# A change to a kernel

A Trainium2 kernel in raw Bass. Each change is traced through the code before it is run; then its result is given, and at the end why.

## The inputs

From the reference program:

~~~python
D_MODEL = 1024
BATCH = 1
SEQ = 1024
DEPTH = 1
DEC_BATCH = 8
DEC_SEQ = 4
PAST_LEN = 8192
PAGE_SIZE = 128
MIX_WIDTH = (3 * D_MODEL) // 2
GROUP_WIDTH = MIX_WIDTH // 3
RET_HEADS = 4
RET_DK = GROUP_WIDTH // RET_HEADS
RET_DV = GROUP_WIDTH // RET_HEADS
RET_CHUNK = 128
LRU_WIDTH = GROUP_WIDTH
LRU_BLOCKS = 8
LRU_BLOCK_W = LRU_WIDTH // LRU_BLOCKS
LRU_C = 8.0
CONV_W = 4
SWA_HEADS = 4
SWA_KV_HEADS = 2
SWA_GROUP = SWA_HEADS // SWA_KV_HEADS
SWA_HEAD_DIM = GROUP_WIDTH // SWA_HEADS
WINDOW = 128
NORM_EPS = 1e-6
NEG_INF = -1e30
SPLIT_SIZES = (RET_HEADS * RET_DK, RET_HEADS * RET_DK, RET_HEADS * RET_DV, RET_HEADS * RET_DV,
               LRU_WIDTH, LRU_WIDTH,
               SWA_HEADS * SWA_HEAD_DIM, SWA_KV_HEADS * SWA_HEAD_DIM, SWA_KV_HEADS * SWA_HEAD_DIM,
               SWA_HEADS * SWA_HEAD_DIM)
IN_WIDTH = sum(SPLIT_SIZES)
SPLIT_IDX = tuple(sum(SPLIT_SIZES[:i + 1]) for i in range(len(SPLIT_SIZES) - 1))
_drawn_inputs = setup_inputs
def setup_inputs(seed: int = 0) -> dict:
    key = jax.random.key(seed)
    ks = jax.random.split(key, 24)
    f32 = jnp.float32
    nrm = lambda k, shape: jax.random.normal(k, shape, dtype=f32)
    u = jax.random.uniform(ks[19], (DEPTH, LRU_WIDTH), dtype=f32, minval=0.9, maxval=0.999)
    p = jnp.power(u, 1.0 / LRU_C)
    lru_lambda = jnp.log(p) - jnp.log1p(-p)
    return {
        'x_prompt': nrm(ks[0], (BATCH, SEQ, D_MODEL)),
        'x_sample': nrm(ks[1], (DEC_BATCH, DEC_SEQ, D_MODEL)),
        'state_ret': 0.5 * nrm(ks[2], (DEPTH, DEC_BATCH, RET_HEADS, RET_DK, RET_DV)),
        'state_lru': 0.5 * nrm(ks[3], (DEPTH, DEC_BATCH, LRU_WIDTH)),
        'state_conv': nrm(ks[4], (DEPTH, DEC_BATCH, CONV_W - 1, LRU_WIDTH)),
        'cache_swa_k': nrm(ks[5], (DEPTH, DEC_BATCH, WINDOW, SWA_KV_HEADS, SWA_HEAD_DIM)),
        'cache_swa_v': nrm(ks[6], (DEPTH, DEC_BATCH, WINDOW, SWA_KV_HEADS, SWA_HEAD_DIM)),
        'norm_g': 1.0 + 0.02 * nrm(ks[7], (DEPTH, D_MODEL)),
        'w_in': nrm(ks[8], (DEPTH, D_MODEL, IN_WIDTH)) * D_MODEL ** -0.5,
        'w_out': nrm(ks[9], (DEPTH, MIX_WIDTH, D_MODEL)) * MIX_WIDTH ** -0.5,
        'ret_norm_g': 1.0 + 0.02 * nrm(ks[10], (DEPTH, RET_HEADS * RET_DV)),
        'conv_w': nrm(ks[11], (DEPTH, CONV_W, LRU_WIDTH)) * CONV_W ** -0.5,
        'conv_b': 0.02 * nrm(ks[12], (DEPTH, LRU_WIDTH)),
        'w_rgate': nrm(ks[13], (DEPTH, LRU_BLOCKS, LRU_BLOCK_W, LRU_BLOCK_W)) * LRU_BLOCK_W ** -0.5,
        'b_rgate': 0.02 * nrm(ks[14], (DEPTH, LRU_WIDTH)),
        'w_igate': nrm(ks[15], (DEPTH, LRU_BLOCKS, LRU_BLOCK_W, LRU_BLOCK_W)) * LRU_BLOCK_W ** -0.5,
        'b_igate': 0.02 * nrm(ks[16], (DEPTH, LRU_WIDTH)),
        'lru_lambda': lru_lambda,
        'q_norm_g': 1.0 + 0.02 * nrm(ks[17], (DEPTH, SWA_HEAD_DIM)),
        'k_norm_g': 1.0 + 0.02 * nrm(ks[18], (DEPTH, SWA_HEAD_DIM)),
        'attn_sinks': nrm(ks[20], (DEPTH, SWA_HEADS)),
    }
def setup_inputs(seed=0):
    import zlib
    import numpy as np
    out = dict(_drawn_inputs(seed))
    spreads = {}
    factors = {'ret_norm_g': 23.288,
     'b_rgate': 8.0,
     'b_igate': 7.087,
     'q_norm_g': 49.637,
     'k_norm_g': 9.03,
     'attn_sinks': 64.0}
    for name, (base, spread) in spreads.items():
        noise = np.random.default_rng([zlib.crc32(name.encode()), seed]).standard_normal(out[name].shape)
        drawn = base * np.exp(spread * noise) if base else spread * noise
        out[name] = __import__('jax').numpy.asarray(drawn.astype(out[name].dtype))
    for name, factor in factors.items():
        out[name] = (out[name] * factor).astype(out[name].dtype)
    return out
~~~

## The kernel

This version passes the check below. Parts that the changes do not touch are left out, as marked.

~~~python
from contextlib import ExitStack
import numpy as np
import concourse.bass as bass
from concourse import mybir
F32 = mybir.dt.float32
F32R = mybir.dt.float32r
ALU = mybir.AluOpType
ACT = mybir.ActivationFunctionType
AX = mybir.AxisListType
P = 128
D = 1024
SEQ = 1024
DB, DS = 8, 4
NS = DB * DS
TOK = SEQ + NS
NT = SEQ // P
KD = D // P
GW = 512
H = 4
DH = GW // H
KM = 3 * GW // P
W_IN = 9 * GW
PIECES = 4
UNIT = 256
NU = W_IN // UNIT
CH = TOK // 3
# ... lines 27 to 32 left out
XS = 4
AKEYS = WINDOW + NS
UNITS = [("v", 0), ("qk", 0), ("v", 1), ("qk", 1), ("qk", 2), ("qk", 3), ("gB", 0), ("gB", 1),
         ("xb", 0), ("xb", 1), ("gC", 0), ("gC", 1), ("kvC", 0), ("qC", 0), ("kvC", 1), ("qC", 1),
         ("gA", 0), ("gA", 1)]
# ... lines 38 to 43 stand in the diff
    kind, i = UNITS[u]
# ... lines 45 to 50 stand in the diff
N_CR = 1316
C_BIAS, C_BIASS = 0, 1024
N_CC = C_BIASS + 2 * AKEYS
def layer(nc, io):
    gammas = [float(1.0 - 2.0 ** (-5.0 - h)) for h in range(H)]
    with ExitStack() as ctx:
        def sb(name, shape, dt=F32, scope=ctx):
            return scope.enter_context(nc.sbuf_tensor(name, shape, dt))
        def sem(name):
            return ctx.enter_context(nc.semaphore(name))
        big = sb("big", [P, 25088], F32R)
        h_hi = big[:, 0:KD * TOK].rearrange("p (k n) -> p k n", k=KD)
        h_lo = big[:, KD * TOK:2 * KD * TOK].rearrange("p (k n) -> p k n", k=KD)
        w_base = 2 * KD * TOK
        wsz = KD * UNIT
# ... lines 66 to 75 stand in the diff
        ones = sb("ones", [P, P])
        par = sb("par", [P, N_PAR])
# ... lines 78 to 84 stand in the diff
        sp_t = sb("sp_t", [P, 8, H])
        flat = mixed[:, 0:2 * H, :].rearrange("p a n -> p (a n)")
        x_in = [flat[:, i * D:(i + 1) * D] for i in range(XS)]
        g_row = flat[:, XS * D:(XS + 1) * D]
        x_sq = flat[:, (XS + 1) * D:(XS + 2) * D]
        qk = [mixed[:, 2 * H + 2 * (h % 2):2 * H + 2 * (h % 2) + 2, :] for h in range(H)]
        with ExitStack() as r:
# ... lines 92 to 99 left out
            S = sb("S", [P, 2, P], scope=r)
# ... lines 101 to 112 left out
        with ExitStack() as r:
            kT = sb("kT", [P, 2, TOK], scope=r)
            v_c = sb("v_c", [P, 2, NT + 1, DH], scope=r)
            cc = sb("cc", [P, N_CC], scope=r)
            qn = sb("qn", [P, 2, 2 * DH], scope=r)
            kn = sb("kn", [P, 2, DH], scope=r)
            qT = sb("qT", [P, 2, 2 * P], scope=r)
            pr = sb("pr", [P, 2, 2, 2 * P], scope=r)
# ... lines 121 to 139 stand in the diff
            lru_set xb_set tails_turned tails_copied
            k_ss k_pow kn_set kT_done kT_set q_ss q_pow qn_half qn_set qT_done qT_set
# ... lines 142 to 148 stand in the diff
            return stat[:, i:i + n]
        block = ctx.enter_context(nc.Block())
        def tile_rows(t):
            return P if t < NT else NS
        def chunk_cols(c):
            return slice(c * P, c * P + tile_rows(c))
        n_stores = {}
        @block.sync
        def _(sp):
            def store(dst, src, name):
                sp.dma_start(dst, src).then_inc(S_[name], 16)
                n_stores[name] = n_stores.get(name, 0) + 16
            def load_w(u):
                if u > 0:
                    sp.wait_ge(S_["w_hi_set"], PIECES * u)
                    sp.wait_ge(S_["w_lo_set"], PIECES * u)
                sp.dma_start(raw[:], io["w_units"][u]).then_inc(S_["raw_in"], 16)
# ... lines 166 to 217 left out
            for half in range(2):
                if half:
                    sp.wait_ge(S_["sav_done"], 1)
                    sp.dma_start(cache[:], io["cache_k"][:, :, 1].rearrange("b w d -> w b d")).then_inc(
                        S_["kcache_in"], 16)
                for t in (NT - 1, NT):
                    n9 = 9 * half + t
                    sp.wait_ge(S_["kn_set"], n9 + 1)
# ... lines 226 to 229 left out
                    for b in range(DB):
                        rows = slice(b * DS, (b + 1) * DS)
                        store(io["s_k"][b, WINDOW - DS:WINDOW, half], kn[rows, n9 % 2, :], "stored_kv")
                        store(io["s_v"][b, WINDOW - DS:WINDOW, half], v_c[rows, half, t, :], "stored_kv")
                load_w(15 + 2 * half)
                sp.wait_ge(S_["kc_turned"], 2 * half + 2)
                sp.dma_start(cache[:], io["cache_v"][:, :, half].rearrange("b w d -> w b d")).then_inc(
                    S_["vcache_in"], 16)
                if half == 0:
# ... lines 239 to 252 stand in the diff
                sp.wait_ge(S_["y_set"], 2 * t + 2)
                if t < NT:
                    store(io["y_prompt"][t * P:(t + 1) * P, :], y_out[:, t % 2, :], f"stored_y{t % 2}")
                else:
                    store(io["y_sample"], y_out[0:NS, t % 2, :], f"stored_y{t % 2}")
                if t + 2 <= NT:
                    sp.dma_start(x_res[0:tile_rows(t + 2), t % 2, :], x_rows(t + 2)).then_inc(
                        S_[f"x_again{t % 2}"], 16)
            for name, n in n_stores.items():
                sp.wait_ge(S_[name], n)
# ... lines 263 to 283 left out
        def _(pe):
            def three_pass(out, a_hi, a_lo, b_hi, b_lo, first, last):
# ... lines 286 to 291 stand in the diff
                if half == 0:
                    if j == 0:
                        pe.wait_ge(S_["w_lo_set"], PIECES * (u + 1))
                        pe.wait_ge(S_["w_hi_set"], PIECES * (u + 1))
                    if g >= 3:
                        name, n = freed(*GROUPS[g - 3])
                        pe.wait_ge(S_[name], n)
                for k in range(4 * half, 4 * half + 4):
                    if UNITS[u][0] in TOKEN_MAJOR:
# ... lines 301 to 306 stand in the diff
                        mt, c = j // 3, j % 3
                        cols = slice(c * CH, (c + 1) * CH)
                        w = [w_part(u % 2, i)[:, k * UNIT + mt * P:k * UNIT + (mt + 1) * P] for i in range(2)]
                        mm = three_pass(bank[:, 0:CH], w[0], w[1], h_hi[:, k, cols], h_lo[:, k, cols],
                                        k == 0, k == KD - 1)
                if half == 1:
                    mm.then_inc(S_["proj_done"], 1)
            def turn_x(t):
                n = tile_rows(t)
                pe.wait_ge(S_["x_scaled"], t + 1)
                for q in range(2):
                    bank = bb[2 * (t % 2) + q]
                    if t >= 2:
                        pe.wait_ge(S_["h_lo_set"], 2 * (t - 2) + q + 1)
                    for i in range(4):
                        k = 4 * q + i
                        mm = pe.transpose(bank[:, i * P:i * P + n], x_in[t % XS][0:n, k * P:(k + 1) * P],
                                          ident[0:n, 0:n])
                    mm.then_inc(S_["x_turned_b" if q else "x_turned_a"], 1)
            def ret_one(m):
                hd, c = divmod(m, 9)
                n, cols = tile_rows(c), chunk_cols(c)
# ... lines 329 to 339 left out
            def ret_two(m):
# ... lines 341 to 350 left out
                if c < NT:
                    mm = pe.matmul(o[:, 0:DH], sT[:, m % 2, :], v, start=True, stop=(c == 0))
                    if c > 0:
                        pe.wait_ge(S_["s_set"], m)
                        mm = pe.matmul(o[:, 0:DH], q_dec[:, m % 2, :], S[:, hd % 2, :], start=False, stop=True)
                else:
                    pe.wait_ge(S_["s0_in"], 16 * (hd + 1))
                    mm = pe.matmul(o[:, 0:NS], v, sT[0:n, m % 2, 0:n], start=True, stop=False,
                                   skip_group_check=True)
                    for b in range(DB):
                        cols = slice(b * DS, (b + 1) * DS)
                        mm = pe.matmul(o[:, cols], s0[:, b, :], q_dec[:, m % 2, cols], start=False,
# ... lines 363 to 369 left out
                if c < NT:
                    mm = pe.matmul(bb[3][:, 0:DH], k_dec[:, m % 2, :], v, start=True, stop=True)
# ... lines 372 to 441 left out
            def att_scores(half, t):
                n8 = 8 * half + t
                pe.wait_ge(S_["qT_set"], 9 * half + t + 1)
                if n8 > 0:
                    pe.wait_ge(S_["biased"], n8)
                for g in range(2):
                    lo = P if t == 0 else 0
                    mm = pe.matmul(bb[1][:, g * 2 * P + lo:(g + 1) * 2 * P],
                                   qT[:, (9 * half + t) % 2, g * P:(g + 1) * P],
                                   kT[:, half, (t - 1) * P + lo:(t + 1) * P], start=(g == 0), stop=True,
                                   skip_group_check=True)
                mm.then_inc(S_["sc_done"], 1)
            def att_turn(half, t):
                n8 = 8 * half + t
                pe.wait_ge(S_["pr_set"], n8 + 1)
                if n8 > 0:
                    pe.wait_ge(S_["pT_set"], n8)
                for kt in range(1 if t == 0 else 0, 2):
                    for g in range(2):
                        mm = pe.transpose(bb[2][:, (kt * 2 + g) * P:(kt * 2 + g + 1) * P],
                                          pr[:, n8 % 2, g, kt * P:(kt + 1) * P], ident[:])
                mm.then_inc(S_["pT_done"], 1)
            def att_values(half, t):
                n8 = 8 * half + t
                pe.wait_ge(S_["pT_set"], n8 + 1)
                if n8 > 0:
                    pe.wait_ge(S_["mix_c"], n8)
                for kt in range(1 if t == 0 else 0, 2):
                    mm = pe.matmul(bb[3][:, 0:2 * P], v_c[:, half, t - 1 + kt, :],
                                   pT[:, n8 % 2, kt * 2 * P:(kt + 1) * 2 * P], start=(kt == 0 or t == 0),
                                   stop=(kt == 1))
                mm.then_inc(S_["av_done"], 1)
            def cache_turn(half, q):
# ... lines 475 to 481 left out
                for i in range(4):
                    mm = pe.transpose(bb[4][:, i * P:(i + 1) * P], cache[:, 4 * q + i, :], ident[:])
# ... lines 484 to 486 left out
            def samp_scores(half):
# ... lines 488 to 493 left out
                mm = pe.matmul(bb[4][0:NS, 2 * NS:4 * NS], kT[:, half, SEQ:TOK], q, start=False, stop=True,
                               skip_group_check=True)
                mm.then_inc(S_["ssT_done"], 1)
            def samp_turn(half):
                pe.wait_ge(S_["ssT_set"], half + 1)
                pe.transpose(bb[4][0:64, 0:P], kcT[:, 0, 0:64], ident[:])
                pe.transpose(bb[4][0:64, P:P + NS], kcT[0:NS, 0, 64:128], ident[0:NS, 0:NS]).then_inc(
                    S_["ss_done"], 1)
            def samp_pturn(half):
# ... lines 503 to 506 left out
                pe.transpose(bb[4][0:NS, 64:128], pn, ident[0:64, 0:64]).then_inc(S_["spT_done"], 1)
            def samp_values(half):
                pe.wait_ge(S_["spT_set"], half + 1)
                pe.wait_ge(S_["vcache_in"], 16 * (half + 1))
                pe.matmul(bb[4][:, 0:64], v_c[0:NS, half, NT, :], kcT[0:NS, 4, 64:128], start=True, stop=False,
                          skip_group_check=True)
                for b in range(DB):
                    mm = pe.matmul(bb[4][:, 8 * b:8 * b + 8], cache[:, b, :], kcT[:, 4, 8 * b:8 * b + 8],
                                   start=False, stop=(b == DB - 1), skip_group_check=True)
                mm.then_inc(S_["sav_done"], 1)
# ... lines 517 to 528 stand in the diff
                    samp_scores(half)
                if s == 24:
# ... lines 531 to 535 left out
            def side(u, s):
# ... lines 537 to 554 left out
                if UNITS[u][0] == "qC" and s == 1:
                    turn_k(9 * UNITS[u][1] + NT)
# ... lines 557 to 559 left out
            for u in range(NU):
                for j in range(n_groups(u)):
# ... lines 562 to 593 stand in the diff
                act.wait_ge(S_["raw_in"], 16 * (u + 1))
                if u >= 2:
                    act.wait_ge(S_["proj_done"], FIRST_GROUP[u - 1])
                cols = slice(piece * wsz // PIECES, (piece + 1) * wsz // PIECES)
                act.activation(w_part(u % 2, 0)[:, cols], raw[:, cols], ACT.Copy).then_inc(S_["w_hi_set"], 1)
            def x_stat(t):
                n = tile_rows(t)
                act.wait_ge(S_[f"x_tile{t % XS}"], 16 * (t // XS + 1))
                if t > 0:
                    act.wait_ge(S_["x_ss"], t)
                act.activation(x_sq[0:n, :], x_in[t % XS][0:n, :], ACT.Square,
                               accum_out=stat[0:n, t % XS:t % XS + 1]).then_inc(S_["x_ss"], 1)
            def x_hi(t):
                n = tile_rows(t)
                for q in range(2):
                    act.wait_ge(S_["x_turned_b" if q else "x_turned_a"], t + 1)
# ... lines 610 to 615 stand in the diff
                act.wait_ge(S_["proj_done"], g + 1)
                bank = pb[g % 3]
                mt, c = j // 3, j % 3
                cols = slice(c * CH, (c + 1) * CH)
# ... lines 620 to 690 left out
            def k_stat(u, j):
# ... lines 692 to 701 left out
                bank = pb[g % 3]
# ... lines 703 to 732 left out
            def att_exp(half, t):
                n8 = 8 * half + t
                act.wait_ge(S_["mx_set"], n8 + 1)
                lo = P if t == 0 else 0
                c = 32 + 8 * (n8 % 2)
                for g in range(2):
                    act.activation(pr[:, n8 % 2, g, lo:], pr[:, n8 % 2, g, lo:], ACT.Exp,
                                   bias=stat[:, c + g:c + g + 1],
                                   accum_out=stat[:, c + 4 + g:c + 5 + g]).then_inc(S_["ex_set"], 1)
                act.activation(stat[:, c + 2:c + 4], stat[:, c + 2:c + 4], ACT.Exp).then_inc(S_["ex_set"], 1)
            def att_pcopy(half, t):
                n8 = 8 * half + t
                act.wait_ge(S_["pT_done"], n8 + 1)
                if n8 >= 2:
                    act.wait_ge(S_["av_done"], n8 - 1)
                lo = 2 * P if t == 0 else 0
                act.activation(pT[:, n8 % 2, lo:], bb[2][:, lo:], ACT.Copy).then_inc(S_["pT_set"], 1)
            def cache_copy(half, q):
                act.wait_ge(S_["kc_turned"], 2 * half + q + 1)
                act.activation(kcT[:, 4 * q:4 * q + 4, :], bb[4][:, :].rearrange("p (b n) -> p b n", b=4),
                               ACT.Copy).then_inc(S_["kc_copied"], 1)
            def samp_copy(half):
                act.wait_ge(S_["ssT_done"], half + 1)
                act.activation(kcT[:, 0, 0:64], bb[4][:, 0:64], ACT.Copy).then_inc(S_["ssT_part"], 1)
                act.activation(kcT[0:NS, 0, 64:128], bb[4][0:NS, 64:128], ACT.Copy).then_inc(S_["ssT_set"], 1)
# ... lines 758 to 763 left out
            def samp_pcopy(half):
                act.wait_ge(S_["spT_done"], half + 1)
# ... lines 766 to 777 stand in the diff
                    samp_copy(half)
# ... lines 779 to 782 left out
            def side(u, s):
                if s in W_AT and u + 1 < NU:
                    w_hi(u + 1, W_AT.index(s))
                if (u, s) == (1, 4):
# ... lines 787 to 794 stand in the diff
                    act.wait_ge(S_["o_ms"], RET_UNIT[u] + 1)
# ... lines 796 to 800 left out
                if UNITS[u][0] == "kvC" and s % 2 == 1 and s >= 3:
                    k_copy(9 * UNITS[u][1] + (s - 3) // 2)
                if UNITS[u][0] == "qC" and s == 1:
                    k_copy(9 * UNITS[u][1] + NT)
                if att_slot(u, s):
                    att_side(*att_slot(u, s))
# ... lines 807 to 828 stand in the diff
                act.activation(sp_t[:, 0, :], par[:, PAR["lam"]:PAR["lam"] + H], ACT.Abs).then_inc(
# ... lines 830 to 839 left out
            for u in range(NU):
                for j in range(n_groups(u)):
                    if u == 0:
                        if j + 3 <= NT:
                            x_stat(j + 3)
# ... lines 845 to 850 stand in the diff
                        q_stat(u, j)
# ... lines 852 to 861 stand in the diff
            def link(ins):
                count[0] += 1
                ins.then_inc(S_["chain_v"], 1)
                dve.wait_ge(S_["chain_v"], count[0])
            def w_low(u, piece):
                dve.wait_ge(S_["w_hi_set"], PIECES * u + piece + 1)
                cols = slice(piece * wsz // PIECES, (piece + 1) * wsz // PIECES)
                dve.tensor_tensor(w_part(u % 2, 1)[:, cols], raw[:, cols], w_part(u % 2, 0)[:, cols].bitcast(F32),
                                  ALU.subtract).then_inc(S_["w_lo_set"], 1)
            def x_scale(t):
                n = tile_rows(t)
                dve.wait_ge(S_["x_pow"], t + 1)
                if t == 0:
                    dve.wait_ge(S_["norm_in"], 32)
                dve.scalar_tensor_tensor(out=x_in[t % XS][0:n, :], in0=x_in[t % XS][0:n, :],
                                         scalar=stat[0:n, 52 + t % XS:53 + t % XS], in1=g_row[0:n, :],
                                         op0=ALU.mult, op1=ALU.mult).then_inc(S_["x_scaled"], 1)
            def x_lo(t):
                n = tile_rows(t)
                for q in range(2):
                    dve.wait_ge(S_["h_hi_set"], 2 * t + q + 1)
                    dve.tensor_tensor(h_lo[:, 4 * q:4 * q + 4, chunk_cols(t)],
# ... lines 884 to 889 stand in the diff
                dve.wait_ge(S_["scores_done"], m + 1)
# ... lines 891 to 906 left out
            def ret_state(m):
# ... lines 908 to 914 left out
                elif c < NT:
                    ins = dve.scalar_tensor_tensor(out=S[:, hd % 2, :], in0=S[:, hd % 2, :],
# ... lines 917 to 921 left out
            def samp_state(hd, q):
                part = s0[:, 4 * q:4 * q + 4, :].rearrange("p b e -> p (b e)")
# ... lines 924 to 959 left out
            def conv(f):
# ... lines 961 to 975 left out
                for j in range(1, CONV):
                    dve.scalar_tensor_tensor(out=out_p, in0=xb[:, i, j:j + SEQ], scalar=w[j], in1=out_p,
                                             op0=ALU.mult, op1=ALU.add)
                    last = dve.scalar_tensor_tensor(out=out_s, in0=samp[:, :, j:j + DS], scalar=w[j], in1=out_s,
# ... lines 980 to 1010 left out
            def k_norm(u, j):
# ... lines 1012 to 1015 left out
                dve.wait_ge(S_["k_ss"], 2 * n9 + 2)
# ... lines 1017 to 1023 left out
            def q_norm(u, j):
# ... lines 1025 to 1030 left out
                for i in range(2):
                    c = 24 + 2 * (n9 % 2) + i
                    ins = dve.scalar_tensor_tensor(out=qn[0:n, n9 % 2, i * DH:(i + 1) * DH],
                                                   in0=pb[g % 3][0:n, i * DH:(i + 1) * DH],
# ... lines 1035 to 1049 stand in the diff
                c = 32 + 8 * (n8 % 2)
                dve.wait_ge(S_["sc_done"], n8 + 1)
                if n8 == 0:
                    dve.wait_ge(S_["cc_in"], 16)
                if n8 >= 2:
                    dve.wait_ge(S_["pT_done"], n8 - 1)
                bias = cc[:, C_BIAS + half * 512:C_BIAS + (half + 1) * 512].rearrange("p (g n) -> p g n", g=2)
                ins = dve.scalar_tensor_tensor(out=pr[:, n8 % 2, :, lo:],
                                               in0=bb[1][:, :].rearrange("p (g n) -> p g n", g=2)[:, :, lo:],
                                               scalar=SCALE, in1=bias[:, :, lo:], op0=ALU.mult, op1=ALU.add)
                ins.then_inc(S_["biased"], 1)
                dve.wait_ge(S_["biased"], n8 + 1)
                sink = par[:, PAR["sink"] + 2 * half:PAR["sink"] + 2 * half + 2]
                link(dve.tensor_reduce(stat[:, c:c + 2], pr[:, n8 % 2, :, lo:], AX.X, ALU.max))
                link(dve.tensor_tensor(stat[:, c:c + 2], stat[:, c:c + 2], sink, ALU.max))
                link(dve.tensor_scalar(stat[:, c:c + 2], stat[:, c:c + 2], -1.0, None, ALU.mult))
                dve.tensor_tensor(stat[:, c + 2:c + 4], stat[:, c:c + 2], sink, ALU.add).then_inc(
                    S_["mx_set"], 1)
            def att_probs(half, t):
                n8 = 8 * half + t
                lo = P if t == 0 else 0
                c = 32 + 8 * (n8 % 2)
                dve.wait_ge(S_["ex_set"], 3 * n8 + 3)
                link(dve.tensor_tensor(stat[:, c + 4:c + 6], stat[:, c + 4:c + 6], stat[:, c + 2:c + 4], ALU.add))
                link(dve.reciprocal(stat[:, c + 4:c + 6], stat[:, c + 4:c + 6]))
                for g in range(2):
                    ins = dve.tensor_scalar(pr[:, n8 % 2, g, lo:], pr[:, n8 % 2, g, lo:],
                                            stat[:, c + 4 + g:c + 5 + g], None, ALU.mult)
                ins.then_inc(S_["pr_set"], 1)
# ... lines 1079 to 1084 left out
            def samp_max(half):
# ... lines 1086 to 1094 left out
                dve.tensor_tensor(stat[0:64, 49:50], stat[0:64, 48:49], sink, ALU.add).then_inc(S_["smx_set"], 1)
# ... lines 1096 to 1101 left out
            def samp_mix(half):
                dve.wait_ge(S_["sav_done"], half + 1)
                for g in range(2):
                    m = mixed[:, 2 * H + 2 * half + g, SEQ:TOK].rearrange("p (b i) -> p b i", b=DB)
                    o = bb[4][:, 0:64].rearrange("p (b g i) -> p b g i", b=DB, g=2)[:, :, g, :]
# ... lines 1107 to 1116 stand in the diff
                    samp_max(half)
# ... lines 1118 to 1121 left out
            def side(u, s):
# ... lines 1123 to 1132 left out
                if u == 1 and s == 3:
                    dve.wait_ge(S_["st_turned"], 1)
                    dve.tensor_copy(st_T[:].rearrange("p f n -> p (f n)"), bb[4][:, 0:H * NS]).then_inc(
                        S_["st_copied"], 1)
                if (u, s) == (1, 6):
# ... lines 1138 to 1145 stand in the diff
                    lru_m2(LRU_AT["m2"][u, s])
                if (u, s) in LRU_AT["scan"]:
# ... lines 1148 to 1150 left out
            for u in range(NU):
# ... lines 1152 to 1159 left out
                for j in range(n_groups(u)):
                    if u == 0:
                        if j + 3 <= NT:
                            x_scale(j + 3)
# ... lines 1164 to 1169 stand in the diff
                        q_norm(u, j)
                    if UNITS[u][0] == "gA":
                        e = 6 * UNITS[u][1] + j
                        dve.wait_ge(S_["act_freed"], freed(u, j)[1])
                        row, cols = e // 3, slice((e % 3) * CH, (e % 3 + 1) * CH)
# ... lines 1175 to 1193 stand in the diff
            count = [0]
            def link(ins):
                count[0] += 1
                ins.then_inc(S_["chain_p"], 1)
                pool.wait_ge(S_["chain_p"], count[0])
# ... lines 1199 to 1202 left out
            def ret_qdec(m):
# ... lines 1204 to 1207 left out
                if c == 0:
                    pool.wait_ge(S_["act_freed"], freed(UNITS.index(("qk", hd)), 5)[1])
# ... lines 1210 to 1213 left out
                pool.tensor_tensor(q_dec[:, m % 2, 0:n], qk[hd][:, 0, chunk_cols(c)], dec, ALU.mult).then_inc(
# ... lines 1215 to 1273 left out
    rows = [(b, g, s) for b in range(DB) for g in range(2) for s in range(DS)]
    for half in range(2):
# ... lines 1276 to 1307 left out
    for half in range(2):
# ... lines 1309 to 1335 left out
    io = {k: nc.dram_tensor(k, v.shape, F32, kind="ExternalInput").ap() for k, v in arrays.items()}
    for name, shape in OUTS.items():
        io[name] = nc.dram_tensor(f"out_{name}", shape, F32, kind="ExternalOutput").ap()
# ... lines 1339 to 1341 left out
~~~

## The check

Each version is built for the chip and then run in the instruction-level simulator with its race detector on. The run must end, and the outputs must be finite and agree with the reference within bounds. A version can fail by a data race, a semaphore race, a deadlock, NaN or inf, wrong values, a read of memory that it has not written, or a refusal by the build. The simulator fills memory that was never written with NaN and refuses most reads of bytes that still belong to an earlier tile.

## Change 1, to the kernel above

~~~diff
--- before.py
+++ after.py
@@ -38,6 +38,7 @@
 TOKEN_MAJOR = ("v", "kvC", "qC")
 def n_groups(u):
     return NT + 1 if UNITS[u][0] in TOKEN_MAJOR else 6
+FOLDS = [u for u in range(NU) if UNITS[u][0] in TOKEN_MAJOR]
 FIRST_GROUP = [sum(n_groups(v) for v in range(u)) for u in range(NU + 1)]
 GROUPS = [(u, j) for u in range(NU) for j in range(n_groups(u))]
 def freed(u, j):
@@ -45,6 +46,8 @@
     if kind in ("kvC", "qC"):
         return "kn_set" if kind == "kvC" else "qn_set", 9 * i + j + 1
     return "act_freed", sum(UNITS[v][0] not in ("kvC", "qC") for v, _ in GROUPS[:FIRST_GROUP[u] + j + 1])
+K_ORDER = [*range(H, KM), *range(H)]
+M_ROWS = (slice(H, KM), slice(0, H))
 PAR = {"ret_g": 0, "conv_w": 4, "conv_b": 20, "b_r": 24, "b_i": 28, "lam": 32, "sink": 36, "sink_s": 40}
 N_PAR = 42
 C_MASK, C_QDEC, C_KDEC, C_MASKS, C_QDECS, C_VSEL = 0, 512, 1024, 1028, 1156, 1284
@@ -66,10 +69,11 @@
         def w_part(slot, part):
             a = w_base + (2 * slot + part) * wsz
             return big[:, a:a + wsz]
-        def wo_part(k, part):
-            a = w_base + 2 * D * k if k < 2 else (k - 2) * 2 * D if k < KM - 2 else \
-                w_base + 2 * wsz + (k - KM + 2) * 2 * D
+        def wo_part(i, part):
+            a = w_base + 2 * D * i if i < 2 else (i - 2) * 2 * D if i < KM - 2 else \
+                w_base + 2 * wsz + (i - KM + 2) * 2 * D
             return big[:, a + part * D:a + (part + 1) * D]
+        h_samp = sb("h_samp", [P, KD, 2 * NS], F32R)
         mixed = sb("mixed", [P, 3 * H, TOK])
         raw = sb("raw", [P, wsz])
         ident = sb("ident", [P, P])
@@ -78,7 +82,6 @@
         gain = sb("gain", [P, 2, DH])
         st_T = sb("st_T", [P, H, NS])
         tails = sb("tails", [P, H, 36])
-        tail_rows = sb("tail_rows", [36, GW])
         stat = sb("stat", [P, 64])
         neghalf = sb("neghalf", [P, NS])
         junk = sb("junk", [P, UNIT])
@@ -121,19 +124,25 @@
             pT = sb("pT", [P, 2, 4 * P], scope=r)
             cache = sb("cache", [P, DB, DH], scope=r)
             kcT = sb("kcT", [P, DB, P], scope=r)
+            tail_rows = sb("tail_rows", [36, GW], scope=r)
         with ExitStack() as r:
             gate_tmp = sb("gate_tmp", [P, 2, CH], scope=r)
-            m_hi = sb("m_hi", [P, 2, KM, P], F32R, scope=r)
-            m_lo = sb("m_lo", [P, 2, KM, P], F32R, scope=r)
+            m_parts = sb("m_parts", [P, 2, 2 * KM * P], F32R, scope=r)
+            m_hi = m_parts[:, :, 0:KM * P].rearrange("p s (k n) -> p s k n", k=KM)
+            m_lo = m_parts[:, :, KM * P:].rearrange("p s (k n) -> p s k n", k=KM)
+            m_samp = m_parts[:, NT % 2, 0:KM * 2 * NS].rearrange("p (k n) -> p k n", k=KM)
             x_res = sb("x_res", [P, 2, D], scope=r)
             y_out = sb("y_out", [P, 2, D], scope=r)
         pb = [ctx.enter_context(nc.psum_tensor(f"proj{i}", [P, 512], F32)) for i in range(3)]
         bb = [ctx.enter_context(nc.psum_tensor(f"branch{i}", [P, 512], F32)) for i in range(5)]
+        y_banks = [(bb[0], bb[1]), (bb[2], bb[3]), (pb[0], pb[1])]
+        ys_banks = (bb[4], pb[2])
+        wo_raw = [raw[:, 0:D], raw[:, D:2 * D], y_out[:, 0, :], y_out[:, 1, :]]
         names = """norm_in const_in cr_in wg_in cc_in x_tile0 x_tile1 x_tile2 x_tile3 raw_in s0_in kcache_in vcache_in
-            x_again0 x_again1 wo_in0 wo_in1
+            x_again0 x_again1 wo_in0 wo_in1 wo_in2 wo_in3
             stored_cache stored_ret stored_tails stored_kv stored_y0 stored_y1
-            ones_set x_ss x_pow x_scaled x_turned_a x_turned_b h_hi_set h_lo_set
-            w_hi_set w_lo_set proj_done act_freed
+            ones_set x_ss x_pow x_scaled x_turned_a x_turned_b h_hi_set h_lo_set hs_hi_set hs_lo_set
+            w_hi_set w_lo_set proj_done act_freed fold_set folded
             scores_done kturn_done masked kdec_set qdec_set vsel_set o_done kv_done kv2_done s_set s2_set
             o_ss o_pow o_ms o_root o_set oT_done mix_a
             st_turned st_copied lam_exp decay_set conv_set gates_done gates_read exp_set m2_set m_set
@@ -142,7 +151,7 @@
             sc_done biased mx_set ex_set pr_set pT_done pT_set av_done mix_c
             kc_turned kc_copied ssT_done ssT_part ssT_set ss_done smx_set sex_set spr_set spT_done
             spT_part spT_set sav_done smix_half smix_c
-            mix_g m_hi_set m_lo_set y_done y_set
+            mix_g m_hi_set m_lo_set y_done y_set ys_done ys_part ys_copied
             chain_v chain_a chain_p""".split()
         S_ = {n: sem(n) for n in names}
         def stat_col(i, n=1):
@@ -239,14 +248,14 @@
                     load_w(16)
             sp.wait_ge(S_["w_hi_set"], PIECES * NU)
             sp.wait_ge(S_["w_lo_set"], PIECES * NU)
-            for k in range(KM):
-                if k >= 2:
-                    sp.wait_ge(S_["w_hi_set"], PIECES * NU + k - 1)
-                    sp.wait_ge(S_["w_lo_set"], PIECES * NU + k - 1)
-                sp.dma_start(raw[:, (k % 2) * D:(k % 2 + 1) * D], io["w_out"][k * P:(k + 1) * P, :]).then_inc(
-                    S_[f"wo_in{k % 2}"], 16)
-                if k == 1:
+            for i, k in enumerate(K_ORDER):
+                if i >= 4:
+                    sp.wait_ge(S_["w_hi_set"], PIECES * NU + i - 3)
+                    sp.wait_ge(S_["w_lo_set"], PIECES * NU + i - 3)
+                if i == 2:
                     sp.wait_ge(S_["m_hi_set"], 1)
+                sp.dma_start(wo_raw[i % 4], io["w_out"][k * P:(k + 1) * P, :]).then_inc(S_[f"wo_in{i % 4}"], 16)
+                if i == 3:
                     for t in range(2):
                         sp.dma_start(x_res[:, t, :], x_rows(t)).then_inc(S_[f"x_again{t}"], 16)
             for t in range(NT + 1):
@@ -286,6 +295,13 @@
                 pe.matmul(out, a_lo, b_hi, start=first, stop=False)
                 pe.matmul(out, a_hi, b_lo, start=False, stop=False)
                 return pe.matmul(out, a_hi, b_hi, start=False, stop=last)
+            def sample_pass(out, a, b_hi, b_lo, first, last):
+                if first:
+                    pe.matmul(out[0:2 * NS, :], a, b_hi, start=True, stop=False)
+                mm = pe.matmul(out[0:NS, :], a[:, 0:NS], b_lo, start=False, stop=False)
+                if not first:
+                    mm = pe.matmul(out[0:2 * NS, :], a, b_hi, start=False, stop=last)
+                return mm
             def group_half(u, j, half):
                 g = FIRST_GROUP[u] + j
                 bank = pb[g % 3]
@@ -301,6 +317,9 @@
                         n = tile_rows(j)
                         cols = chunk_cols(j)
                         w = [w_part(u % 2, i)[:, k * UNIT:(k + 1) * UNIT] for i in range(2)]
+                        if j == NT:
+                            mm = sample_pass(bank[:, 0:UNIT], h_samp[:, k, :], w[0], w[1], k == 0, k == KD - 1)
+                            continue
                         mm = three_pass(bank[0:n, 0:UNIT], h_hi[:, k, cols], h_lo[:, k, cols], w[0], w[1],
                                         k == 0, k == KD - 1)
                     else:
@@ -517,12 +536,12 @@
             def att_side(half, s):
                 if s % 2 == 1 and 0 <= (s - 3) // 2 <= NT and s >= 3:
                     att_q(9 * half + (s - 3) // 2)
-                if s % 2 == 0 and 0 <= (s - 4) // 2 < NT:
-                    att_scores(half, (s - 4) // 2)
-                if s % 2 == 0 and 0 <= (s - 8) // 2 < NT:
-                    att_turn(half, (s - 8) // 2)
-                if s % 2 == 1 and 0 <= (s - 11) // 2 < NT:
-                    att_values(half, (s - 11) // 2)
+                if s % 2 == 1 and 0 <= (s - 5) // 2 < NT:
+                    att_scores(half, (s - 5) // 2)
+                if s % 2 == 0 and 0 <= (s - 10) // 2 < NT:
+                    att_turn(half, (s - 10) // 2)
+                if s % 2 == 0 and 0 <= (s - 12) // 2 < NT:
+                    att_values(half, (s - 12) // 2)
                 if s in (18, 19):
                     cache_turn(half, s - 18)
                 if s == 22:
@@ -562,32 +581,53 @@
                     if u == 0:
                         pe.wait_ge(S_["h_hi_set"], 2 * j + 2)
                         pe.wait_ge(S_["h_lo_set"], 2 * j + 2)
+                        if j == NT:
+                            pe.wait_ge(S_["hs_hi_set"], 2)
+                            pe.wait_ge(S_["hs_lo_set"], 2)
                     for half in range(2):
                         group_half(u, j, half)
                         if u == 0 and half == 0 and j + 2 <= NT:
                             turn_x(j + 2)
                         side(u, 2 * j + half)
-            def out_tile(t, k):
-                n = tile_rows(t)
-                if k == 0:
-                    pe.wait_ge(S_["m_lo_set"], t + 1)
-                    pe.wait_ge(S_["m_hi_set"], t + 1)
-                    if t >= 2:
-                        pe.wait_ge(S_["y_set"], 2 * t - 2)
+            def out_tile(t, i):
+                k = K_ORDER[i]
+                if i == 0 or k == 0:
+                    pe.wait_ge(S_["m_lo_set"], 2 * t + (1 if i == 0 else 2))
+                    pe.wait_ge(S_["m_hi_set"], 2 * t + (1 if i == 0 else 2))
+                if i == 0 and t == 2:
+                    name, c = freed(NU - 1, 5)
+                    pe.wait_ge(S_[name], c)
+                if i == 0 and t >= 3:
+                    pe.wait_ge(S_["y_set"], 2 * t - 4)
                 for q in range(2):
                     cols = slice(q * 512, (q + 1) * 512)
-                    mm = three_pass(bb[2 * (t % 2) + q][0:n, :], m_hi[:, t % 2, k, 0:n], m_lo[:, t % 2, k, 0:n],
-                                    wo_part(k, 0)[:, cols], wo_part(k, 1)[:, cols], k == 0, k == KM - 1)
-                    if k == KM - 1:
+                    out = y_banks[t % 3][q][:, :]
+                    if t == NT:
+                        mm = pe.matmul(out[0:2 * NS, :], m_samp[:, k, :], wo_part(i, 0)[:, cols],
+                                       start=(i == 0), stop=(i == KM - 1))
+                    else:
+                        mm = three_pass(out, m_hi[:, t % 2, k, :], m_lo[:, t % 2, k, :],
+                                        wo_part(i, 0)[:, cols], wo_part(i, 1)[:, cols], i == 0, i == KM - 1)
+                    if i == KM - 1:
+                        mm.then_inc(S_["ys_done" if t == NT else "y_done"], 1)
+            LEAD = KM - 3
+            for i in range(KM):
+                pe.wait_ge(S_["w_hi_set"], PIECES * NU + i + 1)
+                pe.wait_ge(S_["w_lo_set"], PIECES * NU + i + 1)
+                out_tile(0, i)
+                if i < LEAD:
+                    out_tile(1, i)
+            for i in range(LEAD, KM):
+                out_tile(1, i)
+            for t in range(2, NT + 1):
+                for i in range(KM):
+                    out_tile(t, i)
+            for i in range(KM):
+                for q in range(2):
+                    mm = pe.matmul(ys_banks[q][0:NS, :], m_samp[:, K_ORDER[i], 0:NS],
+                                   wo_part(i, 1)[:, q * 512:(q + 1) * 512], start=(i == 0), stop=(i == KM - 1))
+                    if i == KM - 1:
                         mm.then_inc(S_["y_done"], 1)
-            for k in range(KM):
-                pe.wait_ge(S_["w_hi_set"], PIECES * NU + k + 1)
-                pe.wait_ge(S_["w_lo_set"], PIECES * NU + k + 1)
-                out_tile(0, k)
-                out_tile(1, k)
-            for t in range(2, NT + 1):
-                for k in range(KM):
-                    out_tile(t, k)
         @block.scalar
         def _(act):
             def w_hi(u, piece):
@@ -610,6 +650,19 @@
                     act.activation(h_hi[:, 4 * q:4 * q + 4, chunk_cols(t)],
                                    bb[2 * (t % 2) + q][:, :].rearrange("p (k n) -> p k n", k=4)[:, :, 0:n],
                                    ACT.Copy).then_inc(S_["h_hi_set"], 1)
+                    if t == NT:
+                        act.activation(h_samp[:, 4 * q:4 * q + 4, 0:NS],
+                                       bb[2 * (t % 2) + q][:, :].rearrange("p (k n) -> p k n", k=4)[:, :, 0:n],
+                                       ACT.Copy).then_inc(S_["hs_hi_set"], 1)
+            def fold_copy(u):
+                g, f = FIRST_GROUP[u] + NT, FOLDS.index(u)
+                act.wait_ge(S_["proj_done"], g + 1)
+                if UNITS[u][0] == "kvC":
+                    act.wait_ge(S_["k_ss"], 2 * (9 * UNITS[u][1] + NT))
+                if UNITS[u][0] == "qC":
+                    act.wait_ge(S_["q_ss"], 2 * (9 * UNITS[u][1] + NT))
+                act.activation(junk[0:NS, :], pb[g % 3][NS:2 * NS, 0:UNIT], ACT.Copy).then_inc(S_["fold_set"], 1)
+                act.wait_ge(S_["folded"], f + 1)
             def evacuate(u, j):
                 kind, i = UNITS[u]
                 g = FIRST_GROUP[u] + j
@@ -766,12 +819,12 @@
                 act.activation(kcT[:, 4, 0:64], bb[4][:, 0:64], ACT.Copy).then_inc(S_["spT_part"], 1)
                 act.activation(kcT[0:NS, 4, 64:128], bb[4][0:NS, 64:128], ACT.Copy).then_inc(S_["spT_set"], 1)
             def att_side(half, s):
-                if s % 2 == 1 and 0 <= (s - 9) // 2 < NT:
-                    att_pcopy(half, (s - 9) // 2)
+                if s % 2 == 0 and 0 <= (s - 10) // 2 < NT:
+                    att_pcopy(half, (s - 10) // 2)
                 if s % 2 == 1 and s >= 3 and (s - 3) // 2 <= NT:
                     q_copy(9 * half + (s - 3) // 2)
-                if s % 2 == 1 and 0 <= (s - 5) // 2 < NT:
-                    att_exp(half, (s - 5) // 2)
+                if s % 2 == 0 and 0 <= (s - 6) // 2 < NT:
+                    att_exp(half, (s - 6) // 2)
                 if s in (18, 19):
                     cache_copy(half, s - 18)
                 if s == 23:
@@ -787,8 +840,11 @@
                     lam_exp()
                 if (u, s) in ((17, 6), (17, 8)):
                     wo_high((s - 6) // 2)
-                if (u, s) in ((17, 9), (17, 11)):
-                    m_high((s - 9) // 2)
+                if (u, s) in ((17, 3), (17, 4)):
+                    m_high(s - 3, 0)
+                if (u, s) == (17, 10):
+                    m_high(0, 1)
+                    m_high(1, 1)
                 if u in RET_UNIT and 1 <= s < 10:
                     ret_norm(9 * RET_UNIT[u] + s - 1)
                 if u in RET_UNIT and s == 11:
@@ -807,22 +863,24 @@
                 if (u, s) == (TAILS_AT[0], TAILS_AT[1] + 1):
                     act.wait_ge(S_["tails_turned"], 1)
                     act.activation(tail_rows[:], bb[4][0:36, :], ACT.Copy).then_inc(S_["tails_copied"], 1)
-            def wo_high(k):
-                act.wait_ge(S_[f"wo_in{k % 2}"], 16 * (k // 2 + 1))
-                act.wait_ge(S_["proj_done"], FIRST_GROUP[NU - 1 if k < 2 else NU])
-                act.activation(wo_part(k, 0), raw[:, (k % 2) * D:(k % 2 + 1) * D], ACT.Copy).then_inc(
-                    S_["w_hi_set"], 1)
-            def m_high(t):
+            def wo_high(i):
+                act.wait_ge(S_[f"wo_in{i % 4}"], 16 * (i // 4 + 1))
+                act.wait_ge(S_["proj_done"], FIRST_GROUP[NU - 1 if i < 2 else NU])
+                act.activation(wo_part(i, 0), wo_raw[i % 4], ACT.Copy).then_inc(S_["w_hi_set"], 1)
+            def m_high(t, piece):
                 n = tile_rows(t)
-                if t == 0:
+                if t == 0 and piece == 0:
                     act.wait_ge(S_["smix_c"], 2)
                     act.wait_ge(S_["mix_c"], 16)
                     act.wait_ge(S_["stored_kv"], n_stores["stored_kv"])
                 last = min(SEQ if t < NT else TOK, (t + 1) * P)
-                act.wait_ge(S_["mix_g"], 9 + -(-last // CH))
+                if piece == 1:
+                    act.wait_ge(S_["mix_g"], 9 + -(-last // CH))
                 if t >= 2:
                     act.wait_ge(S_["y_done"], 2 * (t - 1))
-                act.activation(m_hi[:, t % 2, :, 0:n], mixed[:, :, chunk_cols(t)], ACT.Copy).then_inc(
+                rows = M_ROWS[piece]
+                hi = m_hi[:, t % 2, rows, :] if t < NT else m_samp[:, rows, 0:NS]
+                act.activation(hi, mixed[:, rows, chunk_cols(t)], ACT.Copy).then_inc(
                     S_["m_hi_set"], 1)
             def lam_exp():
                 act.wait_ge(S_["const_in"], 64)
@@ -845,6 +903,8 @@
                         if j + 2 <= NT:
                             x_hi(j + 2)
                     side(u, 2 * j)
+                    if j == NT:
+                        fold_copy(u)
                     if UNITS[u][0] == "kvC":
                         k_stat(u, j)
                     elif UNITS[u][0] == "qC":
@@ -852,10 +912,16 @@
                     else:
                         evacuate(u, j)
                     side(u, 2 * j + 1)
-            for k in range(2, KM):
-                wo_high(k)
+            for i in range(2, KM):
+                wo_high(i)
             for t in range(2, NT + 1):
-                m_high(t)
+                for piece in range(2):
+                    m_high(t, piece)
+            act.wait_ge(S_["stored_y1"], 16 * (NT // 2))
+            act.wait_ge(S_["ys_done"], 2)
+            for q in range(2):
+                act.activation(y_out[0:NS, 1, q * 512:(q + 1) * 512], y_banks[NT % 3][q][NS:2 * NS, :],
+                               ACT.Copy).then_inc(S_["ys_copied"], 1)
         @block.vector
         def _(dve):
             count = [0]
@@ -884,6 +950,12 @@
                                       bb[2 * (t % 2) + q][:, :].rearrange("p (k n) -> p k n", k=4)[:, :, 0:n],
                                       h_hi[:, 4 * q:4 * q + 4, chunk_cols(t)].bitcast(F32),
                                       ALU.subtract).then_inc(S_["h_lo_set"], 1)
+                    if t == NT:
+                        dve.wait_ge(S_["hs_hi_set"], q + 1)
+                        dve.tensor_tensor(h_samp[:, 4 * q:4 * q + 4, NS:],
+                                          bb[2 * (t % 2) + q][:, :].rearrange("p (k n) -> p k n", k=4)[:, :, 0:n],
+                                          h_samp[:, 4 * q:4 * q + 4, 0:NS].bitcast(F32),
+                                          ALU.subtract).then_inc(S_["hs_lo_set"], 1)
             def ret_mask(m):
                 hd, c = divmod(m, 9)
                 n = tile_rows(c)
@@ -1035,15 +1107,17 @@
                                                    scalar=stat[0:n, c:c + 1], in1=gain[0:n, 0, :],
                                                    op0=ALU.mult, op1=ALU.mult)
                     ins.then_inc(S_["qn_set" if i else "qn_half"], 1)
-            def wo_low(k):
-                dve.wait_ge(S_["w_hi_set"], PIECES * NU + k + 1)
-                dve.tensor_tensor(wo_part(k, 1), raw[:, (k % 2) * D:(k % 2 + 1) * D],
-                                  wo_part(k, 0).bitcast(F32), ALU.subtract).then_inc(S_["w_lo_set"], 1)
-            def m_low(t):
-                n = tile_rows(t)
-                dve.wait_ge(S_["m_hi_set"], t + 1)
-                dve.tensor_tensor(m_lo[:, t % 2, :, 0:n], mixed[:, :, chunk_cols(t)],
-                                  m_hi[:, t % 2, :, 0:n].bitcast(F32), ALU.subtract).then_inc(S_["m_lo_set"], 1)
+            def wo_low(i):
+                dve.wait_ge(S_["w_hi_set"], PIECES * NU + i + 1)
+                dve.tensor_tensor(wo_part(i, 1), wo_raw[i % 4], wo_part(i, 0).bitcast(F32),
+                                  ALU.subtract).then_inc(S_["w_lo_set"], 1)
+            def m_low(t, piece):
+                n, rows = tile_rows(t), M_ROWS[piece]
+                dve.wait_ge(S_["m_hi_set"], 2 * t + piece + 1)
+                hi = m_hi[:, t % 2, rows, :] if t < NT else m_samp[:, rows, 0:NS]
+                lo = m_lo[:, t % 2, rows, :] if t < NT else m_samp[:, rows, NS:]
+                dve.tensor_tensor(lo, mixed[:, rows, chunk_cols(t)], hi.bitcast(F32), ALU.subtract).then_inc(
+                                      S_["m_lo_set"], 1)
             def att_max(half, t):
                 n8 = 8 * half + t
                 lo = P if t == 0 else 0
@@ -1107,10 +1181,10 @@
                     ins = dve.tensor_tensor(m, o, m, ALU.mult)
                     ins.then_inc(S_["smix_c" if g else "smix_half"], 1)
             def att_side(half, s):
-                if s % 2 == 0 and 0 <= (s - 6) // 2 < NT:
-                    att_probs(half, (s - 6) // 2)
-                if s % 2 == 0 and 0 <= (s - 4) // 2 < NT:
-                    att_max(half, (s - 4) // 2)
+                if s % 2 == 1 and 0 <= (s - 7) // 2 < NT:
+                    att_probs(half, (s - 7) // 2)
+                if s % 2 == 1 and 0 <= (s - 5) // 2 < NT:
+                    att_max(half, (s - 5) // 2)
                 if s % 2 == 0 and 0 <= (s - 12) // 2 < NT:
                     att_mix(half, (s - 12) // 2)
                 if s == 25:
@@ -1138,8 +1212,11 @@
                     softplus()
                 if (u, s) in ((17, 7), (17, 9)):
                     wo_low((s - 7) // 2)
-                if (u, s) in ((17, 10), (17, 11)):
-                    m_low(s - 10)
+                if (u, s) in ((17, 4), (17, 5)):
+                    m_low(s - 4, 0)
+                if (u, s) == (17, 10):
+                    m_low(0, 1)
+                    m_low(1, 1)
                 if (u, s) in LRU_AT["conv"]:
                     conv(LRU_AT["conv"][u, s])
                 if (u, s) in LRU_AT["m2"]:
@@ -1164,6 +1241,11 @@
                         if j + 2 <= NT:
                             x_lo(j + 2)
                     side(u, 2 * j)
+                    if j == NT:
+                        bank = pb[(FIRST_GROUP[u] + j) % 3]
+                        dve.wait_ge(S_["fold_set"], FOLDS.index(u) + 1)
+                        dve.tensor_tensor(bank[0:NS, 0:UNIT], bank[0:NS, 0:UNIT], junk[0:NS, :],
+                                          ALU.add).then_inc(S_["folded"], 1)
                     if UNITS[u][0] == "kvC":
                         k_norm(u, j)
                     if UNITS[u][0] == "qC":
@@ -1175,19 +1257,30 @@
                         dve.tensor_tensor(mixed[:, row, cols], mixed[:, row, cols], gate_tmp[:, e % 2, :],
                                           ALU.mult).then_inc(S_["mix_g"], 1)
                     side(u, 2 * j + 1)
-            for k in range(2, KM):
-                wo_low(k)
+            for i in range(2, KM):
+                wo_low(i)
             for t in range(NT + 1):
                 n = tile_rows(t)
-                if 2 <= t + 1 <= NT:
-                    m_low(t + 1)
+                for piece in range(2):
+                    if t + 2 <= NT:
+                        m_low(t + 2, piece)
                 dve.wait_ge(S_[f"x_again{t % 2}"], 16 * (t // 2 + 1))
                 if t >= 2:
                     dve.wait_ge(S_[f"stored_y{t % 2}"], 16 * (t // 2))
+                if t == NT:
+                    dve.wait_ge(S_["ys_done"], 2)
+                    for q in range(2):
+                        cols = slice(q * 512, (q + 1) * 512)
+                        link(dve.tensor_tensor(x_res[0:n, t % 2, cols], y_banks[t % 3][q][0:n, :],
+                                               x_res[0:n, t % 2, cols], ALU.add))
+                        dve.wait_ge(S_["ys_copied"], q + 1)
+                        link(dve.tensor_tensor(x_res[0:n, t % 2, cols], y_out[0:n, 1, cols],
+                                               x_res[0:n, t % 2, cols], ALU.add))
+                banks = ys_banks if t == NT else y_banks[t % 3]
                 for q in range(2):
                     cols = slice(q * 512, (q + 1) * 512)
                     dve.wait_ge(S_["y_done"], 2 * t + q + 1)
-                    dve.tensor_tensor(y_out[0:n, t % 2, cols], bb[2 * (t % 2) + q][0:n, :],
+                    dve.tensor_tensor(y_out[0:n, t % 2, cols], banks[q][0:n, :],
                                       x_res[0:n, t % 2, cols], ALU.add).then_inc(S_["y_set"], 1)
         @block.gpsimd
         def _(pool):
~~~

### Trace

1. The hunks in order.
- `FOLDS` lists the token-major units. `K_ORDER` is 4..11 then 0..3. `M_ROWS` is rows 4..11 and rows 0..3.
- `wo_part` is indexed by position `i`. `h_samp` [128, 8, 64] is added. `tail_rows` moves into the attention scope.
- `m_parts` replaces `m_hi`/`m_lo`, and `m_samp` is a view of slot 0. `y_banks`, `ys_banks` and the four-slot `wo_raw` (two in `raw`, two in `y_out`) are new.
- New semaphores: `wo_in2/3`, `hs_hi_set`, `hs_lo_set`, `fold_set`, `folded`, `ys_done`, `ys_part`, `ys_copied`.
- SP: the `w_out` loads rotate over four slots.
- PE: `sample_pass`, shifted attention steps, `out_tile` over three bank pairs, and a sample tail.
- ACT: `h_samp` copy, `fold_copy`, shifted attention, `m_high(t, piece)`, final `ys_copied`.
- DVE: `h_samp` low part, fold add, `wo_low(i)`, `m_low(t, piece)`, shifted attention, sample sum.

2. Space. Persistent bytes per partition: big 100352, h_samp 2048, mixed 50688, raw 8192, ident 512, ones 512, par 168, gain 1024, st_T 512, tails 576, stat 256, neghalf 128, junk 1024, sp_t 128. The sum is 166120. The attention scope is kT 8448, v_c 9216, cc 5376, qn 2048, kn 1024, qT 2048, pr 4096, pT 4096, cache 4096, kcT 4096, tail_rows 2048, which is 46592. Together that is 212712, against 224 − 16, about 208 KiB, from the Trainium skill's SBUF page, or about 212,800. It fits by about 100 bytes. The retention scope is partly left out, but the persistent part did not grow, since `h_samp` and the old `tail_rows` are both 2048 bytes.

3. `sample_pass`. At k=0, `out[0:64]` starts with both stationary halves against `b_hi`, then `out[0:32]` adds hi·lo. Later k add both. Rows 32..63 hold lo·hi. ACT copies them to `junk[0:32]`; DVE adds `bank[0:NS]` and `junk`, one PSUM input and one SBUF input, which is legal. ACT waits `folded` before `k_stat`, `q_stat` or `evacuate`, so the sum is read after it is written.

4. Does the fold itself block? At j=8, ACT runs `side(u,16)`, copy, wait; DVE runs `side(u,16)`, wait `fold_set`, add. Neither printed side(16) call needs the other's fold. No cycle appears there.

5. Attention shift. `att_max(t)` at s=5+2t waits `pT_done` n8−1, which is `att_turn(t−2)` at PE s=2t+6, one step ahead. PE at 2t+6 needs `pr_set` for t−2 (DVE s=2t+3), `pT_set` for t−3 (ACT s=2t+4) and a freed bank three groups back. PE `att_scores(t)` at 2t+5 needs `biased` from t−1. None needs DVE beyond 2t+4. For t=6 the turn lands at step 18, in the next unit; the printed waits there are `w_lo_set`, `w_hi_set` and the group three back. The `W_AT` list is left out. Nothing printed closes a loop.

6. `w_out` loads. i=0,1 go to `raw` after all 72 weight pieces. i=2,3 go to `y_out`, which overlays pT, cache and kcT, after `m_hi_set` ≥ 1, and that copy waited for `mix_c` 16 and `smix_c` 2. For i=4 the wait is 73, the completion of position 0. The slot reuse is ordered.

7. Now the piece counts of `m_hi_set`. Does the increment order match the formula `2 * t + piece + 1`? ACT issues, in unit 17:
- s=3: `m_high(s - 3, 0)` = (0,0), value 1.
- s=4: (1,0), value 2.
- s=10: `m_high(0, 1)`, value 3, then `m_high(1, 1)`, value 4.

The formula expects (0,0)=1, (0,1)=2, (1,0)=3, (1,1)=4. The two middle values are exchanged.

8. Following the DVE side. At (17,4), `m_low(0,0)` waits for 1 and proceeds. At (17,5), `m_low(s - 4, 0)` is `m_low(1,0)`, with `dve.wait_ge(S_["m_hi_set"], 2 * t + piece + 1)` = 3. The value stands at 2 until ACT reaches `m_high(0, 1)` at (17,10). Would that merely be slow?

9. `m_high(0, 1)` runs `act.wait_ge(S_["mix_g"], 9 + -(-last // CH))`. With t=0, last=128 and CH=1056//3=352, the need is 9+1=10. `mix_g` is incremented only by DVE in the gA groups, between `side(u, 2 * j)` and `side(u, 2 * j + 1)`. Unit 16 gives six. In unit 17, j=0, 1, 2 give three more, so at `side(17,5)`, which follows the j=2 product, the count is 9. The tenth belongs to j=3, after `side(17,6)`, which DVE cannot reach.

10. The cycle is therefore: DVE at (17,5) needs `m_hi_set` 3; the third increment is ACT's `m_high(0, 1)`; that needs `mix_g` 10; the tenth is DVE's own j=3 product, behind the blocked wait. The other printed increments of `m_hi_set` all come from later `m_high` calls on ACT, whose queue is FIFO, so nothing else supplies the third. ACT may stop even earlier, on a gate buffer that DVE has not consumed; that changes nothing.

11. Remaining places, briefly. PE's `m_lo_set` and `m_hi_set` waits use the same 2t+1, 2t+2 numbering, so with the exchanged order tile 0's second-piece wait of 2 would be met by piece (1,0); it lies behind `w_hi_set` waits for late positions and is not reached before the stop. From t=2 on the pieces are issued in order, so the formula agrees there. The sample tail uses bb[4] and pb[2], apart from `y_banks`; `ys_copied` follows `ys_done`. These come after the cycle.

12. Weighing. The LRU and retention lines left out could hide lesser ordering questions around `tail_rows` and rows 4..7 of `mixed`, but these are only possible. The wait of step 8 cannot be met on any schedule. The forecast is a hang in unit 17, with DVE and ACT waiting on each other and PE, SP and the outputs behind them never finishing.

Verdict before the run: it deadlocks (chance of passing: 3 in 100).

### Result

The version failed with a data race.

~~~text
PsumBankConflict: PSUM bank conflict (core 0): DVE READ(branch0) and the earlier Activation READ(branch0) both use PSUM bank 3, partitions 0-31, and nothing orders them: the earlier instruction is Activation instruction #41 and engine DVE is only synchronized with Activation instructions through #40.
Prior Instruction I-5431 : ACT Activation out=[dt.float32r@h_samp_set:[[512, 128], [64, 4], [1, 32]]] in=[dt.float32@branch0_set:[[512, 128], [128, 4], [1, 32]], 0, 1, 0] func=ActivationFunctionType.Copy  update:S[hs_hi_set]++1
Current Instruction I-6656 : DVE TensorTensor wait:S[h_hi_set]>=17 out=[dt.float32r@big_set+9472:[[25088, 128], [1056, 4], [1, 32]]] in=[dt.float32@branch0_set:[[512, 128], [128, 4], [1, 32]], dt.float32@big_set+1024:[[25088, 128], [1056, 4], [1, 32]]] op=AluOpType.subtract  update:S[h_lo_set]++1
~~~

## Trying a fix

The message names two reads of `branch0`, partitions 0-31. The earlier one is the ACT copy into `h_samp` that raises `hs_hi_set`; the current one is the DVE subtract into `h_lo`, which waits only for `h_hi_set` >= 17. For t = NT = 8 and q = 0, 2 * t + q + 1 is 17. ACT copies the bank into `h_hi`, raises 17, and then reads the bank again for the copy that the change added. The `hs_hi_set` wait stands after the subtract, so nothing separates them. A repair must put that wait before the first DVE read; then both ACT reads are finished. Moving the ACT copy would not remove the need for a wait. Steps 7 to 10 also find a later deadlock: pieces are issued (0,0), (1,0), (0,1), (1,1), but `m_low` and `out_tile` count otherwise. Both get the issued order.

~~~diff
--- before.py
+++ after.py
@@ -49,4 +49,6 @@
 K_ORDER = [*range(H, KM), *range(H)]
 M_ROWS = (slice(H, KM), slice(0, H))
+def m_count(t, piece):
+    return t + 2 * piece + 1 if t < 2 else 2 * t + piece + 1
 PAR = {"ret_g": 0, "conv_w": 4, "conv_b": 20, "b_r": 24, "b_i": 28, "lam": 32, "sink": 36, "sink_s": 40}
 N_PAR = 42
@@ -593,6 +595,6 @@
                 k = K_ORDER[i]
                 if i == 0 or k == 0:
-                    pe.wait_ge(S_["m_lo_set"], 2 * t + (1 if i == 0 else 2))
-                    pe.wait_ge(S_["m_hi_set"], 2 * t + (1 if i == 0 else 2))
+                    pe.wait_ge(S_["m_lo_set"], m_count(t, 0 if i == 0 else 1))
+                    pe.wait_ge(S_["m_hi_set"], m_count(t, 0 if i == 0 else 1))
                 if i == 0 and t == 2:
                     name, c = freed(NU - 1, 5)
@@ -947,4 +949,6 @@
                 for q in range(2):
                     dve.wait_ge(S_["h_hi_set"], 2 * t + q + 1)
+                    if t == NT:
+                        dve.wait_ge(S_["hs_hi_set"], q + 1)
                     dve.tensor_tensor(h_lo[:, 4 * q:4 * q + 4, chunk_cols(t)],
                                       bb[2 * (t % 2) + q][:, :].rearrange("p (k n) -> p k n", k=4)[:, :, 0:n],
@@ -952,5 +956,4 @@
                                       ALU.subtract).then_inc(S_["h_lo_set"], 1)
                     if t == NT:
-                        dve.wait_ge(S_["hs_hi_set"], q + 1)
                         dve.tensor_tensor(h_samp[:, 4 * q:4 * q + 4, NS:],
                                           bb[2 * (t % 2) + q][:, :].rearrange("p (k n) -> p k n", k=4)[:, :, 0:n],
@@ -1114,5 +1117,5 @@
             def m_low(t, piece):
                 n, rows = tile_rows(t), M_ROWS[piece]
-                dve.wait_ge(S_["m_hi_set"], 2 * t + piece + 1)
+                dve.wait_ge(S_["m_hi_set"], m_count(t, piece))
                 hi = m_hi[:, t % 2, rows, :] if t < NT else m_samp[:, rows, 0:NS]
                 lo = m_lo[:, t % 2, rows, :] if t < NT else m_samp[:, rows, NS:]
~~~

The subtract now follows both ACT reads of its bank, and ACT's next reads use the other bank. `m_count` gives 1, 2 for the first pieces of tiles 0 and 1 and 3, 4 for the second, so `m_low(1, 0)` no longer needs `mix_g` 10. From tile 2 the numbers are unchanged. No space is added. The main risk is a further fault around `tail_rows`, `junk` or rows 4..7 of `mixed`, where lines are left out. Chance of passing: 66 in 100.

The patched version passed the check.

The run confirms that the patched version is free of the reported conflict and ends; it was not run on a chip. The patch cures the fault. It gives up the overlap of the first DVE subtraction with ACT's second read, for the sample tile, and that overlap was the fault itself. The wait was moved, not added twice. The try says that a repair must move this wait, and that moving the ACT copy would not help; that is too strict. ACT runs in order, so with the copy into `h_samp` issued before the copy into `h_hi`, the existing wait for `h_hi_set` would cover both reads. That form was not run. `m_count` was not tested alone: no run showed the deadlock, so that part rests on the count in the trace.

## Why change 1 failed

The rule is on the Trainium skill's PSUM page: two engines may not access one bank × quadrant at once, two reads included. In the original kernel ACT read the bank once for each q, and `h_hi_set` came from that read, so the one wait covered it.

The second fault, counted but not run, has its own rule: a wait for one of several increments that one in-order engine's compute instructions make on a shared counter must use the order in which the increments are issued, not the order of the tiles.

A chip would be harmed whenever the two reads overlap: the page measures `PSUM_COLLISION` and mostly wrong data for ScalarE-read with VectorE-read.

The trace in hindsight. No step after 1 visited `x_hi` and `x_lo`. Step 1 named the "`h_samp` copy" and the "`h_samp` low part"; step 3 began where `h_samp` is already consumed. No step asked whether the old `h_hi_set` wait still covered every ACT read of the bank.

Step 12 therefore ranked the hang first, though the race lies in unit 0, long before unit 17.

The cycle of steps 7 to 10 recounts correctly. It is a second fault that the first one hid, likely but not run. The patched version is free of it: `m_count` gives 1, 2, 3, 4 in issue order.

To carry over. When a change adds an access to a PSUM bank on one engine, check that every access by another engine to the same bank and quadrant is ordered before or after it. A wait that is to follow several accesses of one in-order engine can count an increment raised by the last of them or by a later compute instruction of that engine; an increment raised by an earlier one of them does not cover the rest. Reads against reads collide too.
